# A change to a kernel

A Trainium2 kernel in Tile. Each change is traced through the code before it is run; then its result is given, and at the end why.

## The inputs

From the reference program:

~~~python
D_MODEL = 2048
BATCH = 1
SEQ = 256
DEPTH = 2
N_MIXERS = 3
HEAD_DIM = 128
N_HEADS = D_MODEL // HEAD_DIM
ROPE_THETA = 10000.0
D_FF = 4 * D_MODEL
EPS = 1e-6
SB_Q_BLOCK = 128
S5_GROUP = 16
S5_GROUPS = D_MODEL // S5_GROUP
S5_STATE = 64
S5_CHUNK = 128
S5_DT_MIN = 0.001
S5_DT_MAX = 0.1
IDX_HEADS = 16
IDX_DIM = 64
DSA_TOPK_MAX = 256
DSA_Q_BLOCK = 32
DSA_IN = 3 * D_MODEL + IDX_HEADS * IDX_DIM + IDX_DIM + IDX_HEADS
kernel_name = "hybrid_sb_s5_dsa_trunk"
_first_inputs = setup_inputs
~~~

The reference program's inputs, by name, type and shape:

~~~text
x: float32 [1, 256, 2048]
c: float32 [1, 2048]
positions: int32 [1, 256]
ln1_g: float32 [2, 2048]
ln2_g: float32 [2, 2048]
ada_w: float32 [2, 2048, 12288]
ada_b: float32 [2, 12288]
mlp_w1: float32 [2, 2048, 8192]
mlp_w2: float32 [2, 8192, 2048]
sb_w_in: float32 [1, 2048, 6144]
sb_q_gain: float32 [1, 128]
sb_k_gain: float32 [1, 128]
sb_w_out: float32 [1, 2048, 2048]
s5_w_in: float32 [1, 2048, 2048]
s5_lambda_re: float32 [1, 128, 64]
s5_lambda_im: float32 [1, 128, 64]
s5_log_dt: float32 [1, 128]
s5_b_re: float32 [1, 128, 64, 16]
s5_b_im: float32 [1, 128, 64, 16]
s5_c_re: float32 [1, 128, 16, 64]
s5_c_im: float32 [1, 128, 16, 64]
s5_d: float32 [1, 2048]
s5_w_glu: float32 [1, 2048, 4096]
dsa_w_in: float32 [0, 2048, 7248]
dsa_q_gain: float32 [0, 128]
dsa_k_gain: float32 [0, 128]
dsa_w_out: float32 [0, 2048, 2048]
~~~

## The kernel

This version passes the check below. Parts that the changes do not touch are left out, as marked.

~~~python
import math
from contextlib import ExitStack
import concourse.bass as bass
import concourse.tile as tile
from concourse import mybir
from concourse._compat import with_exitstack
F32 = mybir.dt.float32
F32R = mybir.dt.float32r
BF = mybir.dt.bfloat16
I32 = mybir.dt.int32
AF = mybir.ActivationFunctionType
OP = mybir.AluOpType
AX = mybir.AxisListType
P = 128
D = 2048
NB = D // P
S = 256
FF = 8192
EPS = 1e-6
ROUND = 12582912.0
class Trunk:
    def __init__(self, ctx, tc, ins, out, dbg=None):
        self.ctx, self.tc, self.nc = ctx, tc, tc.nc
        self.i, self.out, self.dbg = ins, out, dbg or {}
        self.pers = ctx.enter_context(tc.tile_pool(name="pers", bufs=1))
        self.wp = ctx.enter_context(tc.tile_pool(name="wp", bufs=1))
        self.ps = ctx.enter_context(tc.tile_pool(name="ps", bufs=1, space=bass.MemoryType.PSUM))
        self.queue = []
    def consts(self):
        nc, pers = self.nc, self.pers
        it = pers.tile([P, P], I32, name="it")
        nc.gpsimd.iota(it, pattern=[[1, P]], base=0, channel_multiplier=-1)
        self.ident = pers.tile([P, P], F32, name="ident")
        nc.vector.tensor_scalar(self.ident, it, 0.0, None, op0=OP.is_equal)
        self.identb = pers.tile([P, P], BF, name="identb")
        nc.vector.tensor_scalar(self.identb, it, 0.0, None, op0=OP.is_equal)
        self.ones = pers.tile([P, P], F32, name="ones")
        nc.vector.memset(self.ones, 1.0)
        self.nones = pers.tile([P, P], F32, name="nones")
        nc.vector.memset(self.nones, -1.0)
        self.tri = pers.tile([P, P], F32, name="tri")
        nc.vector.tensor_scalar(self.tri, it, 0.0, -1.0, op0=OP.is_le, op1=OP.mult)
        self.causal = pers.tile([P, P], F32, name="causal")
        nc.vector.tensor_scalar(self.causal, it, 0.0, None, op0=OP.is_gt)
        self.negm = pers.tile([P, 3 * P], BF, name="negm")
# ... lines 46 to 50 left out
            self.tc.add_manual_dep(b.ins, a.ins.name, mybir.DependencyInfo(mybir.DependencyClass.NoSync, mybir.DependencyReason.DATA),
                                   reason="order of an accumulation")
    def mp(self):
        return self.ps.tile([P, 512], F32, name="mp", bufs=4)
    def accs(self):
        return self.ps.tile([P, 2, 512], F32, name="acc", bufs=2)
    def split(self, hi, lo, src):
        self.nc.scalar.activation(hi, src, AF.Copy)
        self.nc.vector.tensor_tensor(lo, src, hi.bitcast(F32), op=OP.subtract)
    def weights(self, src, a, b):
        nc = self.nc
        w = self.wp.tile([P, a, b], F32, name="w", bufs=self.nw)
        nc.sync.dma_start(w, src)
        h = self.wp.tile([P, a, b], F32R, name="wh", bufs=self.nh)
        nc.scalar.activation(h, w, AF.Copy)
# ... lines 66 to 84 stand in the diff
        nc = self.nc
        acc = self.accs()
        for t in range(4):
            r0 = 4 * t * P
            H, L = self.weights(w2d[r0:r0 + 4 * P, c0:c0 + 256].rearrange("(a p) b -> p a b", p=P), 4, 256)
            for kk in range(4):
# ... lines 91 to 99 stand in the diff
        nc, pers, i = self.nc, self.pers, self.i
        self.colv = []
        st = self.sp_.tile([P, 3, P], F32, name="vecs")
        for l in range(2):
            nc.scalar.dma_start(st[0:96, l], i["ada_b"][l].rearrange("(r p) -> r p", p=P))
            nc.scalar.dma_start(st[96:112, l], i["ln1_g"][l].rearrange("(r p) -> r p", p=P))
            nc.scalar.dma_start(st[112:128, l], i["ln2_g"][l].rearrange("(r p) -> r p", p=P))
        nc.gpsimd.memset(st[:, 2], 0.0)
        nc.scalar.dma_start(st[0:16, 2], i["c"].rearrange("o (r p) -> (o r) p", p=P))
        nc.scalar.dma_start(st[16:32, 2], i["s5_d"].rearrange("o (r p) -> (o r) p", p=P))
        nc.scalar.dma_start(st[32:33, 2], i["sb_q_gain"])
        nc.scalar.dma_start(st[33:34, 2], i["sb_k_gain"])
        cv = pers.tile([P, 3, P], F32, name="colv")
        pt = self.mp()
        for l in (2, 0, 1):
            nc.tensor.transpose(pt[:, l * P:l * P + P], st[:, l], self.ident)
# ... lines 116 to 124 stand in the diff
        e = self.exp(e, "sil", 16)
        nc.vector.tensor_scalar(e, e, 1.0, None, op0=OP.add)
        r = self.small("silr", 16)
# ... lines 128 to 133 stand in the diff
        nc = self.nc
        xc = self.small(name + "_x", n)
        nc.vector.tensor_scalar(xc, x, -87.0, 88.0, op0=OP.max, op1=OP.min)
        t = self.small(name + "_t", n)
        nc.vector.tensor_scalar(t, xc, 1.4426950408889634, ROUND + 127.0, op0=OP.mult, op1=OP.add)
        k = self.small(name + "_k", n)
        nc.vector.tensor_scalar(k, t, ROUND + 127.0, None, op0=OP.subtract)
        nc.vector.scalar_tensor_tensor(xc, k, -0.693359375, xc, op0=OP.mult, op1=OP.add)
        nc.vector.scalar_tensor_tensor(xc, k, 2.12194440e-4, xc, op0=OP.mult, op1=OP.add)
        q = self.small(name + "_q", n)
        nc.vector.tensor_scalar(q, xc, 1.0 / 5040, None, op0=OP.mult)
        for cf in (1.0 / 720, 1.0 / 120, 1.0 / 24, 1.0 / 6, 0.5, 1.0):
            nc.vector.scalar_tensor_tensor(q, q, cf, xc, op0=OP.add, op1=OP.mult)
        ti = t.bitcast(I32)
# ... lines 148 to 190 stand in the diff
            try:
                next(self.queue[0])
                self.credit -= 1.0
            except StopIteration:
                self.queue.pop(0)
        if not self.queue:
            self.credit = 0.0
    def drain(self, gens=None):
        if gens is not None:
            for g in gens:
                for _ in g:
                    pass
                if g in self.queue:
                    self.queue.remove(g)
            return
# ... lines 206 to 225 stand in the diff
        a = self.wp.tile([P, n], F32, name=name + "a", bufs=2)
        h = self.wp.tile([P, n], F32, name=name + "h", bufs=2)
        nc.vector.tensor_single_scalar(a.bitcast(I32), v.bitcast(I32), 1, op=OP.logical_shift_right)
        nc.vector.tensor_scalar(y.bitcast(I32), a.bitcast(I32), -1.0, float(0x5F3759DF), op0=OP.mult, op1=OP.add)
        nc.vector.tensor_scalar(h, v, -0.5, None, op0=OP.mult)
        for _ in range(3):
            nc.vector.tensor_tensor(a, y, y, op=OP.mult)
# ... lines 233 to 342 stand in the diff
                    nc.scalar.activation(n, n, AF.Ln, bias=1.0)
                    sp = ap.tile([P, 3, P], F32, name="sp")
                    nc.vector.scalar_tensor_tensor(sp.rearrange("p a b -> p (a b)"), zz, 0.0, n, op0=OP.max, op1=OP.add)
# ... lines 346 to 369 stand in the diff
        t = sm("t")
        nc.vector.tensor_scalar(t, x, 2.0 / math.pi, ROUND, op0=OP.mult, op1=OP.add)
        k = sm("k")
        nc.vector.tensor_scalar(k, t, ROUND, None, op0=OP.subtract)
        r = sm("r")
        parts = [1.5703125, 4.837512969970703e-4, 7.549782860069536e-8, 2.5633441515945189e-12]
        src = x
        for p in parts:
            nc.vector.scalar_tensor_tensor(r, k, -p, src, op0=OP.mult, op1=OP.add)
            src = r
        z = sm("z")
        nc.vector.tensor_tensor(z, r, r, op=OP.mult)
        s = sm("s")
        nc.vector.tensor_scalar(s, z, 1.0 / 362880, None, op0=OP.mult)
        for cf in (-1.0 / 5040, 1.0 / 120, -1.0 / 6):
            nc.vector.scalar_tensor_tensor(s, s, cf, z, op0=OP.add, op1=OP.mult)
        nc.vector.scalar_tensor_tensor(s, s, 1.0, r, op0=OP.add, op1=OP.mult)
        c = sm("c")
        nc.vector.tensor_scalar(c, z, -1.0 / 3628800, None, op0=OP.mult)
        for cf in (1.0 / 40320, -1.0 / 720, 1.0 / 24, -0.5):
            nc.vector.scalar_tensor_tensor(c, c, cf, z, op0=OP.add, op1=OP.mult)
        nc.vector.tensor_scalar(c, c, 1.0, None, op0=OP.add)
        b0, b1 = sm("b0"), sm("b1")
# ... lines 393 to 397 left out
        nb = sm("nb")
        nc.vector.tensor_scalar(nb, b0, -1.0, 1.0, op0=OP.mult, op1=OP.add)
        sg = sm("sg")
        nc.vector.tensor_scalar(sg, b1, -2.0, 1.0, op0=OP.mult, op1=OP.add)
        sn, cs = self.small("sc_sin", n), self.small("sc_cos", n)
        tmp = sm("tmp")
        nc.vector.tensor_tensor(tmp, b0, c, op=OP.mult)
        nc.vector.tensor_tensor(sn, nb, s, op=OP.mult)
        nc.vector.tensor_tensor(sn, sn, tmp, op=OP.add)
        nc.vector.tensor_tensor(sn, sn, sg, op=OP.mult)
        nc.vector.tensor_tensor(tmp, b0, s, op=OP.mult)
        nc.vector.tensor_tensor(cs, nb, c, op=OP.mult)
        nc.vector.tensor_tensor(cs, cs, tmp, op=OP.subtract)
        nc.vector.tensor_tensor(cs, cs, sg, op=OP.mult)
        return sn, cs
    def cmul(self, eng, or_, oi, ar, ai, br, bi, t):
# ... lines 414 to 418 left out
        eng.tensor_tensor(oi, t, oi, op=OP.add)
    def s5_params(self, keep, pers):
        nc, i = self.nc, self.i
        nat = pers.tile([64, 3, P], F32, name="s5nat")
        nc.scalar.dma_start(nat[:, 0], i["s5_lambda_re"][0].rearrange("(q a) p -> q (a p)", a=2))
        nc.scalar.dma_start(nat[:, 1], i["s5_lambda_im"][0].rearrange("(q a) p -> q (a p)", a=2))
        ldt = pers.tile([64, 2], F32, name="s5ldt")
        nc.scalar.dma_start(ldt, i["s5_log_dt"][0].rearrange("(q a) -> q a", a=2))
        nc.vector.tensor_copy(nat[:, 2].rearrange("q (a p) -> q a p", a=2), ldt[:, :, None].to_broadcast([64, 2, 64]))
        pt = self.mp()
        for j in range(3):
            nc.tensor.transpose(pt[:, 64 * j:64 * j + 64], nat[:, j], self.ident[0:64, 0:64])
        lam = pers.tile([P, 192], F32, name="lam")
        nc.vector.tensor_copy(lam, pt[:, :192])
        lr, li, ld = lam[:, 0:64], lam[:, 64:128], lam[:, 128:192]
        sm = lambda n: pers.tile([P, 64], F32, name=n)
        km = lambda n: keep.tile([P, 64], F32, name=n)
        self.sp_ = pers
        tt = nc.vector.tensor_tensor
        dt = self.exp(ld, "dt", 64)
        th, lrd = sm("th"), sm("lrd")
# ... lines 440 to 446 left out
        t = sm("s5t")
        self.cmul(nc.vector, ar[2], ai[2], ar[1], ai[1], ar[1], ai[1], t)
        self.cmul(nc.vector, ar[3], ai[3], ar[2], ai[2], ar[1], ai[1], t)
        den, f1, f2 = sm("den"), sm("f1"), sm("f2")
        tt(den, lr, lr, op=OP.mult)
        tt(t, li, li, op=OP.mult)
        tt(den, den, t, op=OP.add)
        nc.vector.reciprocal(den, den)
        am = sm("am1")
        nc.vector.tensor_scalar(am, ar[1], -1.0, None, op0=OP.add)
# ... lines 457 to 459 left out
        tt(f1, f1, f2, op=OP.add)
# ... lines 461 to 470 left out
        c2, s2 = sm("c2"), sm("s2")
        pc, psn = sm("pc"), sm("psn")
        self.cmul(nc.vector, c2, s2, cs, sn, cs, sn, t)
        self.cmul(nc.vector, pc, psn, c2, s2, c2, s2, t)
        tb = pers.tile([P, 64, 4], F32, name="s5tb")
        for tab in (lo, hi):
            nc.vector.memset(tab[:, 0, :, 0:1], 1.0)
            nc.vector.memset(tab[:, 1, :, 0:1], 0.0)
            for n in (1, 2, 4):
                B = lambda a: a[:, :, None].to_broadcast([P, 64, n])
                self.cmul(nc.vector, tab[:, 0, :, n:2 * n], tab[:, 1, :, n:2 * n],
                          tab[:, 0, :, 0:n], tab[:, 1, :, 0:n], B(pc), B(psn), tb[:, :, :n])
                self.cmul(nc.vector, c2, s2, pc, psn, pc, psn, t)
                pc, c2 = c2, pc
                psn, s2 = s2, psn
        self.s5 = dict(ar=ar, ai=ai, fr=fr, fi=fi, m4=m4, lo=lo, hi=hi)
    def s5_block(self, sp, bi, acc_, zH, zL):
        nc, i, s5 = self.nc, self.i, self.s5
        v, g_ = nc.vector, nc.gpsimd
        q0 = 4 * bi
        qs = slice(q0, q0 + 4)
        half = lambda t, a: t[64 * a:64 * a + 64]
        B = sp.tile([P, 2, 4, 16], F32, name="B", bufs=2)
        for c, n in enumerate(("s5_b_re", "s5_b_im")):
            nc.sync.dma_start(B[:, c], i[n][0, 2 * q0:2 * q0 + 8].rearrange("(q a) p c -> (a p) q c", a=2))
        C = sp.tile([P, 2, 2, 64], F32, name="C", bufs=2)
        for c, n in enumerate(("s5_c_re", "s5_c_im")):
            src = i[n][0, 2 * q0:2 * q0 + 8].rearrange("g c p -> (g c) p")
            for dup in range(2):
                nc.sync.dma_start(C[:, c, dup], src)
        pt = self.mp()
        for c in range(2):
            nc.tensor.transpose(pt[:, c * P:c * P + P], C[:, c].rearrange("p a b -> p (a b)"), self.ident)
        CT = sp.tile([P, 2, 4, 16], F32, name="CT", bufs=1)
        for a in range(2):
            nc.scalar.activation(half(CT, a), half(pt, a)[:, 0:256].rearrange("p (c q a e) -> p c q a e", c=2, a=2, e=16)[:, :, :, a], AF.Copy)
        bc = lambda t: t[:, qs][:, :, None].to_broadcast([P, 4, 16])
# ... lines 508 to 522 left out
        g_.tensor_tensor(t1, cr, fr, op=OP.mult)
        g_.tensor_tensor(t2, ci, fi, op=OP.mult)
        g_.tensor_tensor(cf[:, 0], t1, t2, op=OP.subtract)
        g_.tensor_tensor(t1, cr, fi, op=OP.mult)
        g_.tensor_tensor(t2, ci, fr, op=OP.mult)
        g_.tensor_tensor(t1, t1, t2, op=OP.add)
        g_.tensor_scalar(cf[:, 1], t1, -1.0, None, op0=OP.mult)
        for c in range(2):
            for a in range(2):
                g_.tensor_copy(half(CA, a)[:, c, :, 0, a], half(cf, a)[:, c])
        for tau in range(1, 4):
            ar, ai = bc(s5["ar"][tau]), bc(s5["ai"][tau])
            g_.tensor_tensor(t1, cf[:, 0], ar, op=OP.mult)
            g_.tensor_tensor(t2, cf[:, 1], ai, op=OP.mult)
            for a in range(2):
                g_.tensor_tensor(half(CA, a)[:, 0, :, tau, a], half(t1, a), half(t2, a), op=OP.add)
            g_.tensor_tensor(t1, cf[:, 1], ar, op=OP.mult)
            g_.tensor_tensor(t2, cf[:, 0], ai, op=OP.mult)
            for a in range(2):
                g_.tensor_tensor(half(CA, a)[:, 1, :, tau, a], half(t1, a), half(t2, a), op=OP.subtract)
# ... lines 543 to 547 left out
        for j in range(1, 4):
# ... lines 549 to 555 left out
            for a in range(2):
                v.tensor_tensor(half(E, a)[:, 1, :, j, a], half(u1, a), half(u2, a), op=OP.add)
        pk = self.mp()
# ... lines 559 to 562 left out
        for tau in range(1, 4):
            for k in range(tau):
                j = 4 - tau + k
                nc.scalar.activation(KL[32 * j:32 * j + 32, tau - 1], pk[32 * k:32 * k + 32, 0:128].rearrange("p (q a e) -> p q a e", q=4, a=2), AF.Copy)
        VL = sp.tile([P, 2, 4, P], F32, name="VL", bufs=1)
        for c in range(2):
            pe = self.mp()
            for q in range(4):
                nc.tensor.transpose(pe[:, q * P:q * P + P], E[:, c, q].rearrange("p j a e -> p (j a e)"), self.ident)
            nc.scalar.activation(VL[:, c], pe.rearrange("p (q n) -> p q n", q=4), AF.Copy)
        u = sp.tile([P, S], F32, name="u", bufs=2)
        nc.scalar.activation(u, acc_, AF.Copy)
        for q in range(4):
            src = u[32 * q:32 * q + 32].rearrange("p (k i) -> p i k", i=4)
            for j in range(4):
                dst = imc[32 * j:32 * j + 32, q]
                dst = dst[:, 0:64] if j == 0 else dst[:, 1:65]
                s_ = src[:, 0] if j == 0 else src[:, 4 - j]
                if j % 2:
                    nc.scalar.activation(dst, s_, AF.Copy)
                else:
                    nc.vector.tensor_copy(dst, s_)
        T = sp.tile([P, 2, 4, 8, 8], F32, name="T", bufs=1)
        tq = sp.tile([P, 4, 8, 8], F32, name="tq", bufs=1)
        lo = lambda c: s5["lo"][:, c, qs][:, :, None, :].to_broadcast([P, 4, 8, 8])
        hi = lambda c: s5["hi"][:, c, qs][:, :, :, None].to_broadcast([P, 4, 8, 8])
        self.cmul(g_, T[:, 0], T[:, 1], lo(0), lo(1), hi(0), hi(1), tq)
# ... lines 590 to 593 left out
        w2 = sp.tile([P, 4, 64], F32, name="w2", bufs=1)
        G = sp.tile([P, 2, 4, 64], F32, name="G", bufs=1)
        pv = self.mp()
# ... lines 597 to 601 left out
        v.tensor_tensor(w2, vi, Ts, op=OP.mult)
        v.tensor_tensor(R[:, 0], w1, w2, op=OP.add)
        v.tensor_tensor(w1, vi, Tc, op=OP.mult)
        v.tensor_tensor(w2, vr, Ts, op=OP.mult)
        v.tensor_tensor(R[:, 1], w1, w2, op=OP.subtract)
        for q in range(4):
            for c in range(2):
                v.tensor_tensor_scan(G[:, c, q], s5["m4"][:, q0 + q:q0 + q + 1].to_broadcast([P, 64]), R[:, c, q], 0.0,
                                     op0=OP.mult, op1=OP.add)
        St = R
        v.tensor_tensor(w1, G[:, 0], Tc, op=OP.mult)
        v.tensor_tensor(w2, G[:, 1], Ts, op=OP.mult)
        v.tensor_tensor(St[:, 0], w1, w2, op=OP.subtract)
        v.tensor_tensor(w1, G[:, 0], Ts, op=OP.mult)
        v.tensor_tensor(w2, G[:, 1], Tc, op=OP.mult)
        v.tensor_tensor(St[:, 1], w1, w2, op=OP.add)
        y = sp.tile([P, S], F32, name="y", bufs=2)
        py = self.mp()
        ym = []
        for tau in range(4):
            for c in range(2 if tau == 0 else 3):
                for q in range(4):
                    o = py[32 * q:32 * q + 32, 64 * tau:64 * tau + 64]
                    if c < 2:
                        lhs, rhs = CA[:, c, q, tau], St[:, c, q]
                    else:
                        lhs, rhs = KL[:, tau - 1, q], imc[:, q, 1:65]
                    ym.append(nc.tensor.matmul(o, lhs.rearrange("p a e -> p (a e)"), rhs, start=(c == 0), stop=(c == (2 if tau else 1))))
        self.chain(*ym)
        v.scalar_tensor_tensor(y.rearrange("p (k i) -> p i k", i=4), u.rearrange("p (k i) -> p i k", i=4),
                               self.dcol[:, bi:bi + 1], py[:, 0:S].rearrange("p (i k) -> p i k", i=4),
# ... lines 633 to 711 stand in the diff
def build(tc, ins, out, dbg=None):
    with ExitStack() as ctx:
        Trunk(ctx, tc, ins, out, dbg).run()
def kernel(**inputs):
    import numpy as np
    import concourse.bacc as bacc
    from concourse.bass_utils import run_bass_kernel_spmd
    nc = bacc.Bacc("TRN2", target_bir_lowering=False, num_devices=1)
    arrays, ins = {}, {}
    for n in _INS:
        a = np.ascontiguousarray(inputs[n])
        arrays["in_" + n] = a
        ins[n] = nc.dram_tensor("in_" + n, a.shape, mybir.dt.from_np(a.dtype), kind="ExternalInput").ap()
    out = nc.dram_tensor("out", (1, S, D), F32, kind="ExternalOutput").ap()
# ... lines 726 to 729 left out
~~~

## The check

Each version is built for the chip and then run in the instruction-level simulator with its race detector on. The run must end, and the outputs must be finite and agree with the reference within bounds. A version can fail by a data race, a semaphore race, a deadlock, NaN or inf, wrong values, a read of memory that it has not written, or a refusal by the build. The simulator fills memory that was never written with NaN and refuses most reads of bytes that still belong to an earlier tile. Tile gives a tile its slot at its first write; tiles of one tag take their slots in the order in which the code first writes them, while other ready work may be reordered; a deadlock over slots is found when the kernel is built.

## Change 1, to the kernel above

~~~diff
--- before.py
+++ after.py
@@ -66,19 +66,19 @@
         l = self.wp.tile([P, a, b], F32R, name="wl", bufs=self.nh)
         nc.vector.tensor_tensor(l, w, h.bitcast(F32), op=OP.subtract)
         return h, l
-    def gemm_rows(self, w2d, c0, aH, aL, k0, nk):
+    def gemm_rows(self, w2d, c0, aH, aL, k0, k1):
         nc = self.nc
         acc = self.accs()
-        for t in range(nk // 2):
-            r0 = (k0 + 2 * t) * P
+        for t in range(k0 // 2, k1 // 2):
+            r0 = 2 * t * P
             H, L = self.weights(w2d[r0:r0 + 2 * P, c0:c0 + 512].rearrange("(a p) b -> p a b", p=P), 2, 512)
             for kk in range(2):
                 kb = 2 * t + kk
                 for tb in range(2):
                     o, s = acc[:, tb], slice(tb * P, tb * P + P)
-                    nc.tensor.matmul(o, aL[:, kb, s], H[:, kk], start=(kb == 0), stop=False)
-                    nc.tensor.matmul(o, aH[:, kb, s], L[:, kk], start=False, stop=False)
-                    nc.tensor.matmul(o, aH[:, kb, s], H[:, kk], start=False, stop=(kb == nk - 1))
+                    nc.tensor.matmul(o, aL(kb)[:, s], H[:, kk], start=(kb == k0), stop=False)
+                    nc.tensor.matmul(o, aH(kb)[:, s], L[:, kk], start=False, stop=False)
+                    nc.tensor.matmul(o, aH(kb)[:, s], H[:, kk], start=False, stop=(kb == k1 - 1))
             self.pump()
         return acc
     def gemm_cols(self, w2d, c0, aH, aL):
@@ -91,9 +91,9 @@
                 kb = 4 * t + kk
                 for j in range(2):
                     o, s = acc[:, j, :S], slice(j * P, j * P + P)
-                    nc.tensor.matmul(o, L[:, kk, s], aH[:, kb], start=(kb == 0), stop=False)
-                    nc.tensor.matmul(o, H[:, kk, s], aL[:, kb], start=False, stop=False)
-                    nc.tensor.matmul(o, H[:, kk, s], aH[:, kb], start=False, stop=(kb == NB - 1))
+                    nc.tensor.matmul(o, L[:, kk, s], aH(kb), start=(kb == 0), stop=False)
+                    nc.tensor.matmul(o, H[:, kk, s], aL(kb), start=False, stop=False)
+                    nc.tensor.matmul(o, H[:, kk, s], aH(kb), start=False, stop=(kb == NB - 1))
             self.pump()
         return acc
     def vectors(self):
@@ -116,9 +116,8 @@
         nc.vector.tensor_copy(cv.rearrange("p a b -> p (a b)"), pt[:, :384])
         self.cv = cv
         self.dcol = cv[:, 2, 16:32]
-        self.qg = pers.tile([P, 2], F32, name="qg")
-        nc.vector.tensor_scalar(self.qg[:, 0:1], cv[:, 2, 32:33], 128.0 ** -0.5, None, op0=OP.mult)
-        nc.vector.tensor_copy(self.qg[:, 1:2], cv[:, 2, 33:34])
+        self.qkg = pers.tile([P, 1], F32, name="qkg")
+        nc.vector.scalar_tensor_tensor(self.qkg, cv[:, 2, 32:33], 128.0 ** -0.5, cv[:, 2, 33:34], op0=OP.mult, op1=OP.mult)
         c = cv[:, 2, 0:16]
         e = self.small("sil", 16)
         nc.vector.tensor_scalar(e, c, -1.0, None, op0=OP.mult)
@@ -128,6 +127,9 @@
         nc.vector.reciprocal(r, e)
         self.cond = self.pers.tile([P, 16], F32, name="cond")
         nc.vector.tensor_tensor(self.cond, c, r, op=OP.mult)
+        self.cond32 = pers.tile([P, 16, 32], F32, name="cond32")
+        nc.gpsimd.memset(self.cond32, 0.0)
+        nc.vector.tensor_copy(self.cond32[:, :, 0], self.cond)
     def small(self, name, n=64, dt=F32):
         return self.sp_.tile([P, n], dt, name=name)
     def exp(self, x, name, n):
@@ -148,43 +150,67 @@
         nc.vector.tensor_single_scalar(ti, ti, 23, op=OP.logical_shift_left)
         nc.vector.scalar_tensor_tensor(q, q, 1.0, t, op0=OP.add, op1=OP.mult)
         return q
-    def ada_cols(self, layer, vec, dst, plus):
+    def ada_quad(self, layer, groups, on_pe=False):
         nc = self.nc
         w = self.i["ada_w"][layer]
-        for g in range(4):
+        pt, accs, sums = None, [], []
+        for i, (vec, g) in enumerate(groups):
             c0 = vec * D + g * 512
-            acc = self.wp.tile([P, 512], F32, name="adacc", bufs=2)
-            yield from self.ada_acc(w, c0, acc, False)
+            if on_pe:
+                pt = self.mp()
+            else:
+                acc = self.wp.tile([P, 512], F32, name="adacc", bufs=5)
+                accs.append(acc)
+            for t in range(8):
+                wt = self.wp.tile([P, 2, 512], F32, name="adaw", bufs=3)
+                nc.sync.dma_start(wt, w[t * 256:t * 256 + 256, c0:c0 + 512].rearrange("(a p) b -> p a b", p=P))
+                for kk in range(2):
+                    kb = 2 * t + kk
+                    s = self.cond[:, kb:kb + 1]
+                    if on_pe:
+                        j = 32 * (kb % 4)
+                        nc.tensor.matmul(pt[j:j + 32], self.cond32[:, kb], wt[:, kk], start=(kb < 4), stop=(kb >= 12))
+                    elif kb == 0:
+                        nc.vector.tensor_scalar(acc, wt[:, kk], s, None, op0=OP.mult)
+                    else:
+                        nc.vector.scalar_tensor_tensor(acc, wt[:, kk], s, acc, op0=OP.mult, op1=OP.add)
+                yield
+            dst = self.mod[layer][:, vec * 16 + 4 * g:vec * 16 + 4 * g + 4]
+            bias = self.cv[:, layer, vec * 16 + 4 * g:vec * 16 + 4 * g + 4]
+            if on_pe:
+                sm = self.wp.tile([P, 512], F32, name="adacc", bufs=5)
+                nc.scalar.activation(sm, pt, AF.Copy)
+                p2 = self.mp()
+                for b in range(4):
+                    nc.tensor.matmul(p2[:, b:b + 1], sm[:, b * P:b * P + P], self.ones[:, 0:1], start=True, stop=True)
+                nc.vector.tensor_tensor(dst, p2[:, 0:4], bias, op=OP.add)
+        if not on_pe:
             pt = self.mp()
-            for j in range(4):
-                nc.tensor.matmul(pt[:, j:j + 1], acc[:, j * P:j * P + P], self.ones[:, 0:1], start=True, stop=True)
-            b = self.cv[:, layer, vec * 16 + 4 * g:vec * 16 + 4 * g + 4]
-            nc.vector.scalar_tensor_tensor(dst[:, 4 * g:4 * g + 4], pt[:, 0:4], plus, b, op0=OP.add, op1=OP.add)
-    def ada_rows(self, layer, vec, dst):
-        nc = self.nc
-        w = self.i["ada_w"][layer]
-        for g in range(4):
-            c0 = vec * D + g * 512
-            acc = self.wp.tile([P, 512], F32, name="adacc", bufs=2)
-            nc.gpsimd.memset(acc, 0.0)
-            nc.sync.dma_start(acc[0:1], self.i["ada_b"][layer:layer + 1, c0:c0 + 512])
-            yield from self.ada_acc(w, c0, acc, True)
-            pt = self.mp()
-            nc.tensor.matmul(pt, self.ones, acc, start=True, stop=True)
-            nc.scalar.activation(dst[:, g * 512:g * 512 + 512], pt, AF.Copy)
-    def ada_acc(self, w, c0, acc, seeded):
-        nc = self.nc
-        for t in range(8):
-            wt = self.wp.tile([P, 2, 512], F32, name="adaw", bufs=3)
-            nc.sync.dma_start(wt, w[t * 256:t * 256 + 256, c0:c0 + 512].rearrange("(a p) b -> p a b", p=P))
-            for kk in range(2):
-                kb = 2 * t + kk
-                s = self.cond[:, kb:kb + 1]
-                if kb == 0 and not seeded:
-                    nc.vector.tensor_scalar(acc, wt[:, kk], s, None, op0=OP.mult)
-                else:
-                    nc.vector.scalar_tensor_tensor(acc, wt[:, kk], s, acc, op0=OP.mult, op1=OP.add)
-            yield
+            for i in range(4):
+                nc.tensor.matmul(pt[32 * i:32 * i + 32], self.ones[:, 0:32], accs[i], start=True, stop=True)
+            sm = self.wp.tile([P, 512], F32, name="adacc", bufs=5)
+            nc.scalar.activation(sm, pt, AF.Copy)
+            p2 = self.mp()
+            for b in range(4):
+                nc.tensor.transpose(p2[:, b * P:b * P + P], sm[:, b * P:b * P + P], self.ident)
+            src = p2.rearrange("p (b i r) -> p i r b", b=4, i=4)[:, :, 0]
+            for i, (vec, g) in enumerate(groups):
+                dst = self.mod[layer][:, vec * 16 + 4 * g:vec * 16 + 4 * g + 4]
+                bias = self.cv[:, layer, vec * 16 + 4 * g:vec * 16 + 4 * g + 4]
+                nc.vector.tensor_tensor(dst, src[:, i], bias, op=OP.add)
+        for vec, g in groups:
+            if vec % 3 == 1:
+                sc = self.mod[layer][:, vec * 16 + 4 * g:vec * 16 + 4 * g + 4]
+                o = 96 + 16 * (vec // 3) + 4 * g
+                nc.vector.scalar_tensor_tensor(sc, sc, 1.0, self.cv[:, layer, o:o + 4], op0=OP.add, op1=OP.mult)
+    def ada_vec(self, layer, vec):
+        g = self.ada_quad(layer, [(vec, g) for g in range(4)])
+        self.pending[layer, vec] = g
+        return g
+    def need(self, layer, vec):
+        g = self.pending.pop((layer, vec), None)
+        if g is not None:
+            self.drain([g])
     def pump(self):
         self.credit += self.rate
         while self.credit >= 1.0 and self.queue:
@@ -206,20 +232,6 @@
         while self.queue:
             for _ in self.queue.pop(0):
                 pass
-    def mods(self, layer, which):
-        n = "m%d%d" % (layer, which)
-        sc = self.pers.tile([P, 16], F32, name=n + "c")
-        sh = self.pers.tile([P, 16], F32, name=n + "h")
-        gs = self.pers.tile([P, 16], F32, name=n + "g")
-        def gen():
-            yield from self.ada_cols(layer, 3 * which + 1, sc, 1.0)
-            yield from self.ada_cols(layer, 3 * which + 0, sh, 0.0)
-            g = self.cv[:, layer, 96 + 16 * which:112 + 16 * which]
-            self.nc.vector.tensor_tensor(gs, sc, g, op=OP.mult)
-        return gs, sh, gen()
-    def gate(self, layer, which):
-        g = self.pers.tile([P, D], F32, name="gate", bufs=2)
-        return g, self.ada_rows(layer, 3 * which + 2, g)
     def rstd(self, v, n, name):
         nc = self.nc
         y = self.wp.tile([P, n], F32, name=name + "y", bufs=2)
@@ -233,110 +245,143 @@
             nc.vector.tensor_tensor(a, a, h, op=OP.mult)
             nc.vector.scalar_tensor_tensor(y, a, 1.5, y, op0=OP.add, op1=OP.mult)
         return y
-    def add_chunk(self, acc, tb, c0, gate):
-        nc = self.nc
-        t = self.wp.tile([P, 512], F32, name="tmp", bufs=2)
-        nc.vector.tensor_tensor(t, acc, gate[:, c0:c0 + 512], op=OP.mult)
-        nc.vector.tensor_tensor(self.x[:, tb, c0:c0 + 512], self.x[:, tb, c0:c0 + 512], t, op=OP.add)
-    def sumsq(self, ssq, tb, g):
-        t = self.wp.tile([P, 512], F32, name="tmp", bufs=2)
-        xs = self.x[:, tb, g * 512:g * 512 + 512]
-        self.nc.vector.scalar_tensor_tensor(t, xs, 1.0, xs, op0=OP.mult, op1=OP.mult, accum_out=ssq[:, tb, g:g + 1])
-    def new_ssq(self):
-        return self.wp.tile([P, 2, 4], F32, name="ssq", bufs=2)
+    def residual(self, y, kb, layer, vec, sq):
+        nc = self.nc
+        self.need(layer, vec)
+        x = self.xT[:, kb]
+        nc.vector.scalar_tensor_tensor(x, y, self.mod[layer][:, vec * 16 + kb:vec * 16 + kb + 1], x, op0=OP.mult, op1=OP.add)
+        if sq is not None:
+            self.square(sq, kb)
+    def square(self, sq, kb):
+        nc = self.nc
+        if kb == 0:
+            nc.scalar.activation(sq, self.xT[:, kb], AF.Square)
+        else:
+            t = self.wp.tile([P, S], F32, name="sqt", bufs=2)
+            nc.scalar.activation(t, self.xT[:, kb], AF.Square)
+            nc.vector.tensor_tensor(sq, sq, t, op=OP.add)
+    def new_sq(self):
+        return self.wp.tile([P, S], F32, name="sqa", bufs=2)
+    def inv_rms(self, sq):
+        nc = self.nc
+        pt = self.mp()
+        for tb in range(2):
+            nc.tensor.matmul(pt[:, tb:tb + 1], sq[:, tb * P:tb * P + P], self.ones[:, 0:1], start=True, stop=True)
+        v = self.wp.tile([P, 2], F32, name="nv", bufs=2)
+        nc.vector.tensor_scalar(v, pt[:, 0:2], 1.0 / D, EPS, op0=OP.mult, op1=OP.add)
+        r = self.rstd(v, 2, "nr")
+        rb = self.mp()
+        for tb in range(2):
+            nc.tensor.transpose(rb[:, tb * P:tb * P + P], r[:, tb:tb + 1].to_broadcast([P, P]), self.ident)
+        out = self.wp.tile([P, S], F32, name="rms", bufs=1)
+        nc.scalar.activation(out, rb[:, :S], AF.Copy)
+        return out
+    def modulate(self, rms, layer, which, k0, k1):
+        nc = self.nc
+        if k0 == 0:
+            self.hH = self.pers.tile([P, NB, S], F32R, name="hH")
+            self.hL = self.pers.tile([P, NB, S], F32R, name="hL")
+        self.need(layer, 3 * which)
+        self.need(layer, 3 * which + 1)
+        m = self.mod[layer]
+        for kb in range(k0, k1):
+            h = self.wp.tile([P, S], F32, name="hf", bufs=3)
+            nc.vector.tensor_tensor(h, self.xT[:, kb], rms, op=OP.mult)
+            g, b = (3 * which + 1) * 16 + kb, 3 * which * 16 + kb
+            nc.scalar.activation(h, h, AF.Identity, scale=m[:, g:g + 1], bias=m[:, b:b + 1])
+            self.split(self.hH[:, kb], self.hL[:, kb], h)
+    def h(self):
+        hH, hL = self.hH, self.hL
+        return (lambda kb: hH[:, kb]), (lambda kb: hL[:, kb])
     @with_exitstack
-    def normed(ctx, self, ssq, gs, sh):
-        nc = self.nc
-        v = self.wp.tile([P, 2], F32, name="nv", bufs=2)
-        nc.vector.tensor_reduce(v, ssq, axis=AX.X, op=OP.add)
-        nc.vector.tensor_scalar(v, v, 1.0 / D, EPS, op0=OP.mult, op1=OP.add)
-        r = self.rstd(v, 2, "nr")
-        hH = self.pers.tile([P, NB, S], F32R, name="hH")
-        hL = self.pers.tile([P, NB, S], F32R, name="hL")
-        np_ = ctx.enter_context(self.tc.tile_pool(name="np", bufs=2, reuse_waits="tile"))
-        for g in range(4):
-            xs = np_.tile([P, 2, 512], F32, name="xs", bufs=1)
-            for tb in range(2):
-                nc.vector.tensor_scalar(xs[:, tb], self.x[:, tb, g * 512:g * 512 + 512], r[:, tb:tb + 1], None, op0=OP.mult)
-            for j in range(4):
-                kb = 4 * g + j
-                pt = self.mp()
-                for tb in range(2):
-                    nc.tensor.transpose(pt[:, tb * P:tb * P + P], xs[:, tb, j * P:j * P + P], self.ident)
-                h = np_.tile([P, S], F32, name="hf")
-                nc.scalar.activation(h, pt[:, :S], AF.Identity, scale=gs[:, kb:kb + 1], bias=sh[:, kb:kb + 1])
-                self.split(hH[:, kb], hL[:, kb], h)
-        return hH, hL
-    @with_exitstack
-    def mlp(ctx, self, layer, hH, hL, gate, ssq, store=False):
+    def mlp(ctx, self, layer, sq, last=False):
         nc = self.nc
         w1, w2 = self.i["mlp_w1"][layer], self.i["mlp_w2"][layer]
+        hH, hL = self.h()
         rp = ctx.enter_context(self.tc.tile_pool(name="rp", bufs=2, reuse_waits="tile"))
         for q in range(4):
-            aH = self.pers.tile([P, NB, S], F32R, name="aH")
-            aL = self.pers.tile([P, NB, S], F32R, name="aL")
+            aH = rp.tile([P, NB, S], F32R, name="aH", bufs=1)
+            aL = rp.tile([P, NB, S], F32R, name="aL", bufs=1)
             for g in range(8):
                 acc = self.gemm_cols(w1, q * 2048 + g * 256, hH, hL)
                 r = rp.tile([P, 2, S], F32, name="rl")
                 nc.scalar.activation(r, acc[:, :, :S], AF.Relu)
-                nc.vector.tensor_tensor(r, r, r, op=OP.mult)
+                nc.scalar.activation(r, r, AF.Square)
                 self.split(aH[:, 2 * g:2 * g + 2], aL[:, 2 * g:2 * g + 2], r)
-            for g in range(4):
-                acc = self.gemm_rows(w2[q * 2048:q * 2048 + 2048], g * 512, aH, aL, 0, 16)
-                for tb in range(2):
-                    self.add_chunk(acc[:, tb], tb, g * 512, gate)
-                    if q == 3:
-                        if ssq is not None:
-                            self.sumsq(ssq, tb, g)
-                        if store:
-                            nc.scalar.dma_start(self.out[0, tb * P:tb * P + P, g * 512:g * 512 + 512],
-                                                self.x[:, tb, g * 512:g * 512 + 512])
-    def attention(self, hH, hL, gate, ssq):
+            for g in range(8):
+                acc = self.gemm_cols(w2[q * 2048:q * 2048 + 2048], g * 256, lambda kb: aH[:, kb], lambda kb: aL[:, kb])
+                for j in range(2):
+                    self.residual(acc[:, j, :S], 2 * g + j, layer, 5, sq if q == 3 else None)
+                if q == 3 and last:
+                    ot = rp.tile([P, 2, S], F32, name="ot")
+                    pt = self.mp()
+                    for j in range(2):
+                        for tb in range(2):
+                            nc.tensor.transpose(pt[:, tb * S + j * P:tb * S + j * P + P], self.xT[:, 2 * g + j, tb * P:tb * P + P], self.ident)
+                    nc.scalar.activation(ot, pt.rearrange("p (t c) -> p t c", t=2), AF.Copy)
+                    nc.sync.dma_start(self.out[0, :, g * 256:g * 256 + 256].rearrange("(t p) c -> p t c", p=P), ot)
+    def attention(self, rms, sq):
         nc, tc = self.nc, self.tc
         w_in, w_out = self.i["sb_w_in"][0], self.i["sb_w_out"][0]
-        oH = self.pers.tile([P, NB, S], F32R, name="aH")
-        oL = self.pers.tile([P, NB, S], F32R, name="aL")
+        mm = nc.tensor.matmul
+        oH, oL = [], []
         with tc.tile_pool(name="att", bufs=2, reuse_waits="tile") as ap:
+            parts = [[None] * 3 for _ in range(4)]
+            hH, hL = self.h()
+            for hg in range(4):
+                for part in range(3):
+                    acc = self.gemm_rows(w_in, part * D + hg * 512, hH, hL, 0, 8)
+                    t = ap.tile([P, 8, P], F32, name="part", bufs=13)
+                    nc.scalar.activation(t.rearrange("p (t h) d -> p t (h d)", t=2), acc, AF.Copy)
+                    parts[hg][part] = t
+            self.drain(self.second)
+            self.modulate(rms, 0, 0, 8, 16)
+            self.rate = 1.2
             for hg in range(4):
                 ss = ap.tile([P, 2, 8], F32, name="ss")
-                raw = []
-                for part in range(2):
-                    acc = self.gemm_rows(w_in, part * D + hg * 512, hH, hL, 0, 16)
-                    qr = ap.tile([P, 8, P], F32, name="qr")
-                    nc.scalar.activation(qr.rearrange("p (t h) d -> p t (h d)", t=2), acc, AF.Copy)
-                    for tb in range(2):
-                        sq = ap.tile([P, 4, P], F32, name="sq", bufs=1)
-                        qs = qr[:, 4 * tb:4 * tb + 4]
-                        nc.vector.tensor_tensor(sq, qs, qs, op=OP.mult)
-                        nc.vector.tensor_reduce(ss[:, part, 4 * tb:4 * tb + 4], sq, axis=AX.X, op=OP.add)
-                    raw.append(qr)
-                acc = self.gemm_rows(w_in, 2 * D + hg * 512, hH, hL, 0, 16)
-                v = ap.tile([P, 2, 512], F32, name="v")
-                nc.scalar.activation(v, acc, AF.Copy)
+                for part in range(3):
+                    acc = self.gemm_rows(w_in, part * D + hg * 512, hH, hL, 8, 16)
+                    t = parts[hg][part]
+                    tv = t.rearrange("p (t h) d -> p t (h d)", t=2)
+                    nc.vector.tensor_tensor(tv, tv, acc, op=OP.add)
+                    if part < 2:
+                        for tb in range(2):
+                            s2 = ap.tile([P, 4, P], F32, name="s2", bufs=1)
+                            nc.scalar.activation(s2, t[:, 4 * tb:4 * tb + 4], AF.Square)
+                            nc.vector.tensor_reduce(ss[:, part, 4 * tb:4 * tb + 4], s2, axis=AX.X, op=OP.add)
+                qr, kr, v = parts[hg]
                 ssf = ss.rearrange("p a b -> p (a b)")
                 nc.vector.tensor_scalar(ssf, ssf, 1.0 / P, EPS, op0=OP.mult, op1=OP.add)
                 r = self.rstd(ssf, 16, "qk")
+                nc.vector.tensor_tensor(qr, qr, r[:, 0:8][:, :, None].to_broadcast([P, 8, P]), op=OP.mult)
                 qkT = []
                 for part in range(2):
-                    qr = raw[part]
-                    nc.vector.tensor_tensor(qr, qr, r[:, part * 8:part * 8 + 8][:, :, None].to_broadcast([P, 8, P]), op=OP.mult)
+                    src = parts[hg][part]
                     qT = ap.tile([P, 4, S], F32, name="qT%d" % part)
                     for hp in range(2):
                         pt = self.mp()
                         for h in range(2):
                             for tb in range(2):
                                 c = h * 256 + tb * P
-                                nc.tensor.transpose(pt[:, c:c + P], qr[:, tb * 4 + 2 * hp + h], self.ident)
-                        nc.vector.tensor_scalar(qT[:, 2 * hp:2 * hp + 2].rearrange("p a b -> p (a b)"), pt,
-                                                self.qg[:, part:part + 1], None, op0=OP.mult)
+                                nc.tensor.transpose(pt[:, c:c + P], src[:, tb * 4 + 2 * hp + h], self.ident)
+                        dst = qT[:, 2 * hp:2 * hp + 2].rearrange("p a b -> p (a b)")
+                        if part == 0:
+                            nc.vector.tensor_scalar(dst, pt, self.qkg, None, op0=OP.mult)
+                        else:
+                            nc.scalar.activation(dst, pt, AF.Copy)
                     qkT.append(qT)
+                ohT = ap.tile([P, 4, S], F32R, name="part", bufs=13)
+                olT = ap.tile([P, 4, S], F32R, name="part", bufs=13)
+                oH.append(ohT)
+                oL.append(olT)
                 for h in range(4):
                     q, k = qkT[0][:, h], qkT[1][:, h]
                     z = self.mp()
-                    nc.tensor.matmul(z[:, 0:256], k[:, 0:P], q, start=True, stop=True)
-                    nc.tensor.matmul(z[:, 256:384], k[:, P:S], q[:, P:S], start=True, stop=True)
+                    mm(z[:, 0:256], k[:, 0:P], q, start=True, stop=True)
+                    mm(z[:, 256:384], k[:, P:S], q[:, P:S], start=True, stop=True)
                     zz = ap.tile([P, 384], F32, name="zz")
-                    nc.scalar.activation(zz, z[:, 0:384], AF.Copy)
+                    nc.scalar.activation(zz[:, 0:256], z[:, 0:256], AF.Copy, scale=r[:, 8 + h:9 + h])
+                    nc.scalar.activation(zz[:, 256:384], z[:, 256:384], AF.Copy, scale=r[:, 12 + h:13 + h])
                     n = ap.tile([P, 384], F32, name="n")
                     nc.scalar.activation(n, zz, AF.Abs)
                     nc.scalar.activation(n, n, AF.Exp, scale=-1.0)
@@ -346,24 +391,20 @@
                     for d in (0, 2):
                         nc.gpsimd.tensor_tensor(sp[:, d], sp[:, d], self.causal, op=OP.mult)
                     g_ = self.mp()[:, 0:384]
-                    mm = nc.tensor.matmul
                     self.chain(mm(g_, self.identb, self.negm, start=True, stop=False),
                                mm(g_[:, 0:256], self.tri, sp[:, 0:2], start=False, stop=False),
                                mm(g_[:, 256:384], self.tri, sp[:, 2], start=False, stop=False),
                                mm(g_[:, P:256], self.nones, sp[:, 2], start=False, stop=True))
-                    w = zz
-                    nc.vector.tensor_tensor(w, zz, g_, op=OP.add)
-                    nc.scalar.activation(w, w, AF.Exp)
+                    nc.vector.tensor_tensor(zz, zz, g_, op=OP.add)
+                    nc.scalar.activation(zz, zz, AF.Exp)
                     o = self.mp()
-                    nc.tensor.matmul(o[:, 0:256], v[:, 0, h * P:h * P + P], w[:, 0:256], start=True, stop=False)
-                    nc.tensor.matmul(o[:, P:256], v[:, 1, h * P:h * P + P], w[:, 256:384], start=False, stop=True)
-                    hd = hg * 4 + h
-                    self.split(oH[:, hd], oL[:, hd], o[:, :S])
-            for g in range(4):
-                acc = self.gemm_rows(w_out, g * 512, oH, oL, 0, 16)
-                for tb in range(2):
-                    self.add_chunk(acc[:, tb], tb, g * 512, gate)
-                    self.sumsq(ssq, tb, g)
+                    mm(o[:, 0:256], v[:, h], zz[:, 0:256], start=True, stop=False)
+                    mm(o[:, P:256], v[:, 4 + h], zz[:, 256:384], start=False, stop=True)
+                    self.split(ohT[:, h], olT[:, h], o[:, :S])
+            for g in range(8):
+                acc = self.gemm_cols(w_out, g * 256, lambda kb: oH[kb // 4][:, kb % 4], lambda kb: oL[kb // 4][:, kb % 4])
+                for j in range(2):
+                    self.residual(acc[:, j, :S], 2 * g + j, 0, 2, sq)
     def sincos(self, x, n):
         nc = self.nc
         sm = lambda s: self.small("sc_" + s, n)
@@ -633,79 +674,96 @@
                                op0=OP.mult, op1=OP.add)
         nc.scalar.activation(y, y, AF.Gelu_apprx_tanh)
         self.split(zH[:, bi], zL[:, bi], y)
-    def s5_mixer(self, hH, hL, gate, ssq):
+    @with_exitstack
+    def s5_mixer(ctx, self, sq):
         nc, tc = self.nc, self.tc
         w_in, w_glu = self.i["s5_w_in"][0], self.i["s5_w_glu"][0]
-        zH = self.pers.tile([P, NB, S], F32R, name="aH")
-        zL = self.pers.tile([P, NB, S], F32R, name="aL")
+        zp = ctx.enter_context(tc.tile_pool(name="zp", bufs=1, reuse_waits="tile"))
+        zH = zp.tile([P, NB, S], F32R, name="zH")
+        zL = zp.tile([P, NB, S], F32R, name="zL")
+        hH, hL = self.h()
         with tc.tile_pool(name="s5", bufs=1, reuse_waits="tile") as sp:
             for bi in range(8):
                 acc = self.gemm_cols(w_in, bi * 256, hH, hL)
                 for b in range(2):
                     self.s5_block(sp, 2 * bi + b, acc[:, b, :S], zH, zL)
+        self.rate = 0.6
         with tc.tile_pool(name="glu", bufs=2, reuse_waits="tile") as gp:
-            for g in range(4):
-                acc = self.gemm_rows(w_glu, D + g * 512, zH, zL, 0, 16)
-                sg = gp.tile([P, 2, 512], F32, name="sg")
-                nc.scalar.activation(sg, acc, AF.Sigmoid)
-                acc = self.gemm_rows(w_glu, g * 512, zH, zL, 0, 16)
-                for tb in range(2):
-                    nc.vector.tensor_tensor(sg[:, tb], acc[:, tb], sg[:, tb], op=OP.mult)
-                    self.add_chunk(sg[:, tb], tb, g * 512, gate)
-                    self.sumsq(ssq, tb, g)
+            z = (lambda kb: zH[:, kb]), (lambda kb: zL[:, kb])
+            for g in range(8):
+                acc = self.gemm_cols(w_glu, D + g * 256, *z)
+                sg = gp.tile([P, 2, S], F32, name="sg")
+                nc.scalar.activation(sg, acc[:, :, :S], AF.Sigmoid)
+                acc = self.gemm_cols(w_glu, g * 256, *z)
+                nc.vector.tensor_tensor(sg, acc[:, :, :S], sg, op=OP.mult)
+                for j in range(2):
+                    self.residual(sg[:, j], 2 * g + j, 1, 2, sq)
     def dump(self, name):
         if name in self.dbg:
-            for tb in range(2):
-                self.nc.gpsimd.dma_start(self.dbg[name][0, tb * P:tb * P + P], self.x[:, tb])
+            self.nc.gpsimd.dma_start(self.dbg[name].rearrange("(k p) t -> p k t", p=P), self.xT)
+    @with_exitstack
+    def load_x(ctx, self, sq):
+        nc = self.nc
+        xp = ctx.enter_context(self.tc.tile_pool(name="xp", bufs=1, reuse_waits="tile"))
+        x = xp.tile([P, 2, D], F32, name="xn")
+        for tb in range(2):
+            nc.sync.dma_start(x[:, tb], self.i["x"][0, tb * P:tb * P + P])
+        for k in range(8):
+            pt = self.mp()
+            for j in range(2):
+                for tb in range(2):
+                    nc.tensor.transpose(pt[:, j * S + tb * P:j * S + tb * P + P], x[:, tb, (2 * k + j) * P:(2 * k + j) * P + P], self.ident)
+            nc.vector.tensor_copy(self.xT[:, 2 * k:2 * k + 2].rearrange("p a b -> p (a b)"), pt)
+            for j in range(2):
+                self.square(sq, 2 * k + j)
     def run(self):
         nc = self.nc
         self.nw, self.nh = 4, 3
-        self.rate, self.credit = 0.0, 0.0
+        self.rate, self.credit, self.pending = 0.0, 0.0, {}
         self.consts()
-        self.x = self.pers.tile([P, 2, D], F32, name="x")
+        self.xT = self.pers.tile([P, NB, S], F32, name="xT")
+        self.mod = [self.pers.tile([P, 96], F32, name="mod%d" % l) for l in range(2)]
         with self.tc.tile_pool(name="tmp0", bufs=1) as self.sp_:
             self.vectors()
-        for tb in range(2):
-            nc.scalar.dma_start(self.x[:, tb], self.i["x"][0, tb * P:tb * P + P])
-        ssq = self.new_ssq()
-        for tb in range(2):
-            for g in range(4):
-                self.sumsq(ssq, tb, g)
-        gs, sh, gen = self.mods(0, 0)
-        self.drain([gen])
-        gate1, gen1 = self.gate(0, 0)
-        gs2, sh2, gen2 = self.mods(0, 1)
-        gate2, gen3 = self.gate(0, 1)
-        self.queue += [gen1, gen2, gen3]
-        self.rate = 1.0
-        hH, hL = self.normed(ssq, gs, sh)
-        ssq = self.new_ssq()
-        self.attention(hH, hL, gate1, ssq)
+        first = self.ada_quad(0, [(1, 0), (0, 0), (1, 1), (0, 1)], on_pe=True)
+        for _ in range(8):
+            next(first)
+        sq = self.new_sq()
+        self.load_x(sq)
+        self.drain([first])
+        second = self.ada_quad(0, [(1, 2), (0, 2), (1, 3), (0, 3)])
+        self.second = [second]
+        self.queue += [second, self.ada_vec(0, 2), self.ada_vec(0, 4), self.ada_vec(0, 3)]
+        mid = self.queue[1:]
+        rms = self.inv_rms(sq)
+        self.modulate(rms, 0, 0, 0, 8)
+        self.rate = 0.67
+        sq = self.new_sq()
+        self.attention(rms, sq)
         self.dump("x1")
-        self.drain([gen2])
-        hH, hL = self.normed(ssq, gs2, sh2)
-        gs, sh, gen = self.mods(1, 0)
-        self.queue += [gen]
+        self.drain(mid)
+        self.modulate(self.inv_rms(sq), 0, 1, 0, 16)
+        nxt = [self.ada_vec(1, 1), self.ada_vec(1, 0), self.ada_vec(1, 2)]
+        self.queue += [self.ada_vec(0, 5)] + nxt
         keep = self.ctx.enter_context(self.tc.tile_pool(name="s5k", bufs=1))
         with self.tc.tile_pool(name="s5t", bufs=1) as tmp:
             self.s5_params(keep, tmp)
-        ssq = self.new_ssq()
-        self.rate = 0.6
-        self.mlp(0, hH, hL, gate2, ssq)
+        sq = self.new_sq()
+        self.rate = 0.5
+        self.mlp(0, sq)
         self.dump("x2")
-        self.drain([gen])
-        gate1, gen1 = self.gate(1, 0)
-        gs2, sh2, gen2 = self.mods(1, 1)
-        gate2, gen3 = self.gate(1, 1)
-        self.queue += [gen1, gen2, gen3]
+        self.drain(nxt)
+        mid = [self.ada_vec(1, 4), self.ada_vec(1, 3)]
+        self.queue += mid + [self.ada_vec(1, 5)]
+        self.rate = 1.2
+        self.modulate(self.inv_rms(sq), 1, 0, 0, 16)
+        sq = self.new_sq()
+        self.s5_mixer(sq)
+        self.dump("x3")
+        self.drain(mid)
+        self.modulate(self.inv_rms(sq), 1, 1, 0, 16)
         self.rate = 1.0
-        hH, hL = self.normed(ssq, gs, sh)
-        ssq = self.new_ssq()
-        self.s5_mixer(hH, hL, gate1, ssq)
-        self.dump("x3")
-        self.drain([gen2])
-        hH, hL = self.normed(ssq, gs2, sh2)
-        self.mlp(1, hH, hL, gate2, None, store=True)
+        self.mlp(1, None, last=True)
 _INS = ["x", "c", "ln1_g", "ln2_g", "ada_w", "ada_b", "mlp_w1", "mlp_w2", "sb_w_in", "sb_q_gain", "sb_k_gain",
         "sb_w_out", "s5_w_in", "s5_lambda_re", "s5_lambda_im", "s5_log_dt", "s5_b_re", "s5_b_im", "s5_c_re",
         "s5_c_im", "s5_d", "s5_w_glu"]
~~~

### Trace

1. The diff, hunk by hunk.
- `gemm_rows` takes `k0, k1` and accessor functions; `gemm_cols` takes accessors.
- `vectors`: `qg` becomes `qkg` [P,1]; `cond32` [P,16,32] is added.
- `ada_quad`, `ada_vec` and `need` replace `ada_cols`, `ada_rows` and `ada_acc`; tag `adacc` goes from 2 to 5 slots, `adaw` stays at 3.
- `mods`, `gate`, `add_chunk`, `sumsq` and `normed` are removed; `residual`, `square`, `inv_rms`, `modulate` and `h` are added, with tags `sqt`, `sqa`, `rms`, `hf`.
- `mlp`: `aH`/`aL` move to pool `rp`, w2 goes through `gemm_cols`, and `ot` is added.
- `attention`: K is split in halves, tag `part` has 13 slots, and k normalisation moves to `zz`.
- `s5_mixer` gets pool `zp`, `load_x` is added, and `run` is reordered.

2. `gemm_rows`. For (0,8), t=0..3, kb=0..7, start at 0, stop at 7. For (8,16), t=4..7, r0=1024..1792, kb=8..15, start at kb==8. Each `acc[:, tb]` is its own bank. The halves are joined by `tensor_tensor(tv, tv, acc)`: [P,2,512] on both sides, one PSUM input. Correct.

3. `ada_quad` on the PE. kb writes `pt[j:j+32]` with j=32*(kb%4), start for kb<4, stop for kb>=12. Does the start at kb=1 clear quadrant 0's bits? The Trainium skill's PSUM page says that `first_mm` clears the bank only on the quadrants written, so each group of four (kb=0,4,8,12) accumulates alone. `cond32` is zero except in column 0 of each 32, so rows 0, 32, 64 and 96 hold partial sums and the rest are written zeros. `p2[:, b:b+1]` sums all 128 rows. Bytes of `cond32`: memset over all, then `cond` into `[:, :, 0]`, before the first `next(first)`.

4. `ada_quad` on DVE. Four accs are reduced by `ones[:, 0:32]` into one quadrant each, every row of a quadrant equal. After the transposes, column b*128+32*i+r of `p2` holds group i, block b. `"p (b i r) -> p i r b"` gives r=32, and `[:, :, 0]` leaves [P,4,4]; `src[:, i]` is four columns at step 128. That matches `dst` columns vec*16+4g+b. The bias is in SBUF, so there is one PSUM input.

5. Slots of `adacc`: four accs plus `sm` make exactly five. Can two half-finished generators coexist, which could lock up? They would if `need` or `drain` took one behind a started head. Count of nexts, 32 per generator:
- First half of attention: 12*4 pumps*0.67=32.16, so 32 nexts of `second`; `drain(self.second)` ends it with nothing else started.
- Second half: 48*1.2=57.6, so (0,2) ends and (0,4) is at about 25. `need(0,2)` meets an exhausted generator. W_out adds 38.4, total about 96: (0,3) stands at its last yield, and `drain(mid)` ends it.
- mlp 0: 32*0.5 plus 2 gives about 18 nexts of (0,5), the head; `need(0,5)` finishes it. About 110 nexts remain for the 96 of `nxt`.
- s5: 38.4+38.4=76.8, so (1,4) and (1,3) are done and (1,5) is at about 12. `drain(mid)` touches only exhausted ones.
- mlp 1: (1,5) gets 32 more pumps and ends before its `need`.
At no point are two open, so five slots suffice.

6. `mp` slots. `pt` of `first`'s group 0 stays open across `load_x`, which writes eight `mp` tiles. `pt`'s reader `nc.scalar.activation(sm, pt, AF.Copy)` depends only on its own matmuls, and `sm` has a free slot. Even with strict rotation the fifth tile waits for a reader that is ready. No cycle. PSUM: 4 + 2*2 = 8 banks.

7. Tag `part`. Twelve tiles fill 12 slots; `ohT` of hg 0 is the 13th. `olT` of hg 0 is the 14th and wants the slot of q0, whose last readers are the transposes printed before. The 15th and 16th (hg 1) take k0 and v0; v0 is last read at h=3 of hg 0. The 17th to 20th take q1, k1, v1, q2, all finished by then. F32R and F32 are both 4096 bytes. Closed.

8. Attention arithmetic. `r` is indexed part*8+4*tb+h. k's factor is per key, and keys are the partitions of `z`: columns 0:256 use keys of tb 0 with `r[:, 8+h]`, columns 256:384 use tb 1 with `r[:, 12+h]`. Both gains are per d, so their product on q is right. `v[:, h]` and `v[:, 4 + h]` match the old `v[:, 0]` and `v[:, 1]`.

9. SBUF during attention, in bytes.
- pers: constants 4096, colv 1536, qkg 32, cond 64, cond32 2048, xT 16384, mod 768, hH/hL 32768 = 57696.
- wp: w/wh/wl 40960, adaw 12288, adacc 10240, rstd 576, sqt/sqa 4096, nv 64, rms 1024, hf 3072 = 72320.
- att: part 53248, ss 128, s2 2048, qT 16384, zz/n/sp 9216 = 81024.
The total is 211040, against about 208 KiB. The version before sums to 104800+62144+44160=211104, so this one is 64 bytes smaller. In mlp: 57696+72320+32768+4096+4096=170976 plus `keep`, against 171040 plus `keep` before. The mixer replaces 166944 by 162784 beside the same pools. It fits.

10. Norm path. `inv_rms`: lhsT = `sq[:, tb]` gives token sums on partitions; transposing `r[:, tb:tb+1].to_broadcast([P, P])` gives r[token] along the free axis on every partition. A zero step along the free axis is an ordinary element step. `square` writes `sq` whole at kb==0, and every caller visits kb=0 first. `rms` has one slot and is last read in `modulate(rms, 0, 0, 8, 16)`, before the next `inv_rms`.

11. `modulate`. kb 0..7 reads mod columns 0..7 and 16..23, written by `first`; kb 8..15 comes after `drain(self.second)`. The gain fold runs only for vec%3==1, after `dst` is written, with cv columns 96+16*(vec//3). The first half's matmuls read only hH 0..7.

12. `residual` has y in PSUM (or `sg`) and x in SBUF, with a [P,1] scalar: legal. mlp w2 via `gemm_cols` puts features on partitions, matching `xT`. The final `pt` columns tb*256+j*128 read as [t, c] match the store. `load_x` fills `xT` in the same order and its pool closes after its readers. The removed blocks took no hand-written waits with them.

13. Nothing followed to a failure. The riskiest accesses are the shared `part` slots, closed by the transposes that end q0 before `olT` is written, and the five `adacc` slots, closed by the queue order in step 5. Space is tight but below the passing version. The operand forms new here (a broadcast transpose input, Copy with a pointer scale) leave a little doubt. The forecast is a pass.

Verdict before the run: it passes the check (chance of passing: 87 in 100).

### Result

The version passed the check.

## Why change 1 passed

A near version read memory that it had not written, or went out of bounds:

~~~text
RuntimeError: Attempt to read data for sbuf tensor mod0_83 (id: 15) accessed memory that's uninitialized
~~~

From that version to this one:

~~~diff
--- before.py
+++ after.py
@@ -205,5 +205,11 @@
                 nc.vector.scalar_tensor_tensor(sc, sc, 1.0, self.cv[:, layer, o:o + 4], op0=OP.add, op1=OP.mult)
     def ada_vec(self, layer, vec):
-        return self.ada_quad(layer, [(vec, g) for g in range(4)])
+        g = self.ada_quad(layer, [(vec, g) for g in range(4)])
+        self.pending[layer, vec] = g
+        return g
+    def need(self, layer, vec):
+        g = self.pending.pop((layer, vec), None)
+        if g is not None:
+            self.drain([g])
     def pump(self):
         self.credit += self.rate
@@ -242,4 +248,5 @@
     def residual(self, y, kb, layer, vec, sq):
         nc = self.nc
+        self.need(layer, vec)
         x = self.xT[:, kb]
         nc.vector.scalar_tensor_tensor(x, y, self.mod[layer][:, vec * 16 + kb:vec * 16 + kb + 1], x, op0=OP.mult, op1=OP.add)
@@ -275,4 +282,6 @@
             self.hH = self.pers.tile([P, NB, S], F32R, name="hH")
             self.hL = self.pers.tile([P, NB, S], F32R, name="hL")
+        self.need(layer, 3 * which)
+        self.need(layer, 3 * which + 1)
         m = self.mod[layer]
         for kb in range(k0, k1):
@@ -711,5 +720,5 @@
         nc = self.nc
         self.nw, self.nh = 4, 3
-        self.rate, self.credit = 0.0, 0.0
+        self.rate, self.credit, self.pending = 0.0, 0.0, {}
         self.consts()
         self.xT = self.pers.tile([P, NB, S], F32, name="xT")
~~~

The weak place is the first `self.residual(acc[:, j, :S], 2 * g + j, layer, 5, ...)` of `self.mlp(0, sq)`. It reads `self.mod[0]` from column 80. `ada_quad` without `on_pe` writes those columns only after all 32 yields.

`self.queue` holds `ada_vec(0, 5)` first. With `self.rate = 0.5`, eight `gemm_cols` on w1 and one on w2 give 36 pumps, so 18 nexts. The generator is suspended and no instruction writing these columns exists yet. Tile orders only accesses that have been issued, so it cannot repair this.

`self.need(layer, vec)` in `residual` pops the generator from `self.pending` and drains it. Its last `tensor_tensor(dst, src[:, i], bias, ...)` is therefore issued ahead of the read.

The near version lacks exactly this. Its message names `mod0_83` as uninitialized, but not the instruction. The reader is likely this residual, since the other `mod[0]` reads are covered: vectors 0 and 1 by `drain([first])` and `drain(self.second)`, vector 2 by its 32 yields having ended within the 57 nexts of the second half, and vectors 3 and 4 by `drain(mid)`. The rule comes from the code: a deferred writer must be issued before its reader.

On a chip. No chip run of this version is shown, and a pass in the simulator leaves that open.

The trace in hindsight. Step 5 decided it: 18 nexts of 32, then "`need(0,5)` finishes it". It asked that only about `adacc` slots, however. Step 11 checked the `mod` columns that `modulate` reads in the first norm, but no step asked whether the columns of vector 5, from 80 on, would be read unwritten. Step 13 accordingly named `part` and `adacc` as the riskiest accesses.

Step 5, "(1,5) gets 32 more pumps": 36 come before its `need`, 32 from w1 and 4 from the first w2 block. At rate 1.0 the roughly 20 yields left end either way.

The byte sums of step 9 recount correctly, from printed tiles only. The pass settles, for build and simulator, the broadcast transpose input, `AF.Copy` with a pointer scale, and the open `mp` tile of step 6.

To carry over. When work is moved into generators advanced by a pump, count the nexts reached at the first read of each result; where they do not exceed the generator's yields, since the code after the last yield needs one more next, find the line that drains it before that read.
